# A change to a kernel

A Trainium2 kernel in Tile. Each change is traced through the code before it is run; then its result is given, and at the end why.

## The inputs

From the reference program:

~~~python
D_MODEL = 1024
BATCH = 1
SEQ = 256
DEPTH = 1
N_MIXERS = 4
NORM_EPS = 1e-6
GLA_HEADS = 4
GLA_DK = D_MODEL // 2
GLA_DV = D_MODEL
GLA_RANK = 16
GLA_TAU = 16.0
GLA_CHUNK = 64
GLA_IN = 2 * GLA_DK + 2 * GLA_DV + GLA_RANK
RWKV_HEAD = 64
RWKV_HEADS = D_MODEL // RWKV_HEAD
RWKV_DECAY_RANK = 64
RWKV_A_RANK = 64
RWKV_GATE_RANK = 128
RWKV_GN_EPS = 64e-5
RWKV_SHIFT_MIXES = 6
SB_HEADS = 16
SB_HEAD_DIM = D_MODEL // SB_HEADS
SB_BLOCK = 128
ML_HEADS = 4
ML_DK = D_MODEL // 2
ML_DV = D_MODEL
ML_CHUNK = 64
ML_IN = 2 * ML_DK + 2 * ML_DV + 2 * ML_HEADS
FFN_DIM = 2816
CONV_WIDTH = 3
ATT_HEADS = 8
ATT_HEAD_DIM = 128
KV_LATENT = 256
IDX_HEADS = 8
IDX_DIM = 64
TOPK_MAX = 256
Q_BLOCK = 128
ATT_SCALE = ATT_HEAD_DIM ** -0.5
INDEX_SCALE = (IDX_HEADS ** -0.5) * (IDX_DIM ** -0.5)
DN_HEADS = 8
DN_DK = 128
DN_DV = 128
CONV_WIDTH_2 = 4
CHUNK = 64
N_GROUPS = 4
EXPERTS_PER_GROUP = 8
N_EXPERTS = N_GROUPS * EXPERTS_PER_GROUP
EXPERT_TOPK = 2
EXPERT_FF = 512
MOE_BLOCK = 128
def setup_inputs(seed=0):
    out = dict(first_inputs(seed))
    for name, value in second_inputs(seed + 1).items():
        if name != "x":
            out[name + "_2"] = value
    return out
def setup_inputs(seed=0):
    import zlib
    import numpy as np
    out = dict(_drawn_inputs(seed))
    spreads = {}
    factors = {'l0_gla_out_norm': 2.958,
     'l0_norm2': 2.858,
     'l0_ffn_conv_b': 2.822,
     'b_ada_2': 3.515,
     'kv_norm_g_2': 7.494,
     'dn_norm_g_2': 31.643}
    for name, (base, spread) in spreads.items():
        noise = np.random.default_rng([zlib.crc32(name.encode()), seed]).standard_normal(out[name].shape)
        drawn = base * np.exp(spread * noise) if base else spread * noise
        out[name] = jnp.asarray(drawn.astype(out[name].dtype))
    for name, factor in factors.items():
        out[name] = (out[name] * factor).astype(out[name].dtype)
    return out
~~~

## The kernel

This version passes the check below. Parts that the changes do not touch are left out, as marked.

~~~python
import itertools
from contextlib import ExitStack
import numpy as np
import concourse.bass as bass
import concourse.tile as tile
from concourse import mybir
F32 = mybir.dt.float32
F32R = mybir.dt.float32r
I32 = mybir.dt.int32
AF = mybir.ActivationFunctionType
ALU = mybir.AluOpType
AX = mybir.AxisListType.X
# ... lines 13 to 17 left out
CAP = 64
NRAW, NHI, NLO = 6, 4, 4
# ... lines 20 to 28 left out
    same = (s // 64) == (t // 64)
# ... lines 30 to 44 left out
    for tb in range(2):
# ... lines 46 to 55 left out
    return np.ascontiguousarray(np.concatenate(arrs, axis=1))
# ... lines 57 to 75 left out
def build(tc, I, out, dbg=None):
# ... lines 77 to 79 left out
def _build(ctx, tc, nc, I, out, dbg):
    pe, act, dve, pool = nc.tensor, nc.scalar, nc.vector, nc.gpsimd
    keep = ctx.enter_context(tc.tile_pool(name="keep", bufs=1))
    wp = ctx.enter_context(tc.tile_pool(name="wp", bufs=3))
    resp = ctx.enter_context(tc.tile_pool(name="resp", bufs=2))
    xsp = ctx.enter_context(tc.tile_pool(name="xsp", bufs=1))
    smp = ctx.enter_context(tc.tile_pool(name="smp", bufs=4))
    pm = ctx.enter_context(tc.tile_pool(name="pm", bufs=4, space=PSUM))
    ps = ctx.enter_context(tc.tile_pool(name="ps", bufs=4, space=PSUM))
# ... lines 89 to 92 left out
    def bank(pool_=None, name="bank"):
        p = ps if pool_ is None else pool_
        return p.tile([128, 512], F32, tag="b", name=name)
# ... lines 96 to 98 left out
    rp = rstk.enter_context(tc.tile_pool(name="early", bufs=1, side="right", reuse_waits="tile"))
# ... lines 100 to 119 left out
    def C(n):
        o, s = C_COLS[n]
        return cst[:, o:o + s] if o < N_KEEP else cst2[:, o - N_KEEP:o - N_KEEP + s]
# ... lines 123 to 128 left out
    ident = C("ident")
    def row(n, pl, eng=None, **kw):
        r = pl.tile([128, 1024], F32, name="row_" + n, **kw)
        i = R_NAMES.index(n)
        (eng or pool).dma_start(out=r, in_=I["rows"][i * 1024:(i + 1) * 1024].partition_broadcast(128))
# ... lines 134 to 136 left out
    def wload(src, kn, cn):
        raw = wp.tile([128, kn, cn], F32, tag="raw", name="raw", bufs=NRAW)
# ... lines 139 to 157 left out
        for ct in range(-(-ncols // 256)):
# ... lines 159 to 169 left out
    def linA_(xs, w, K, c0, sink, head=1, tail=1, fine=1):
        xh, xl = xs
        KT = K // 128
        for ct in range(2):
# ... lines 174 to 181 left out
            for i, (k0, kn) in enumerate(tiles):
                held.append((k0, kn) + wload(kslice(w, k0, kn, c0 + ct * 512, 512), kn, 512))
                last = i == len(tiles) - 1
# ... lines 185 to 188 left out
                for tb in range(2):
                    for c in range(n):
                        cs = slice(c * 512 // n, (c + 1) * 512 // n)
# ... lines 192 to 215 left out
    def xtile(slot, dt=F32, name="xt", shape=(8, 256)):
        return xsp.tile([128] + list(shape), dt, tag=f"x{slot}", name=name)
    def split_pair(h, l):
        return xtile(h, F32R, "xh"), xtile(l, F32R, "xl")
    def tsplit_block(src, tb, xs, scale=1.0, kqs=(0, 1)):
# ... lines 221 to 260 left out
    def norm_split(src, g, tmp, tb, xs, r):
        for c in range(2):
            cs = slice(c * 512, (c + 1) * 512)
# ... lines 264 to 271 left out
    for tb in range(2):
# ... lines 273 to 282 left out
    def ada(m, kk):
        raw = wp.tile([128, 1024], F32, tag="raw", name="raw_a", bufs=NRAW)
# ... lines 285 to 288 left out
        with tc.issue_after(lo_last[0]):
            cs = condT[:, kk:kk + 1]
# ... lines 291 to 344 left out
    def spread(src, n, ct, p=None):
# ... lines 346 to 351 left out
    def spread_to(out, src, n):
        for ct in range(2):
            act.activation(out=out[:, ct * 512:(ct + 1) * 512], in_=spread(src, n, ct), func=AF.Copy)
        return out
# ... lines 356 to 359 left out
    with gla:
# ... lines 361 to 390 left out
        for tb in range(2):
# ... lines 392 to 395 left out
        for tb in range(2):
# ... lines 397 to 420 left out
        ki, ke = en, ed
# ... lines 422 to 425 left out
        after = mm_last[0]
        scT = g4([2, 4, 128], "scT")
        ket = g4([2, 4, 128], "ket")
        for tb in range(2):
# ... lines 430 to 444 left out
        after = mm_last[0]
        S = [None] * 4
        og = []
        for tb in range(2):
            og.append(g4([1024], "og"))
            for h in range(4):
# ... lines 451 to 454 left out
                for half in range(2):
                    n = tb * 2 + half
                    rs = slice(half * 64, half * 64 + 64)
                    if n > 0:
                        pe.matmul(o[rs], lhsT=qd[:, h, n * 64:(n + 1) * 64], rhs=S[h], start=False, stop=True,
                                  skip_group_check=True)
# ... lines 461 to 473 left out
        for tb in range(2):
# ... lines 475 to 491 left out
    with tc.tile_pool(reuse_waits="tile", name="ffn", bufs=2) as fp:
# ... lines 493 to 503 left out
        for tb in range(2):
            xn = xn2[tb]
            act.activation(out=xn[:, c0], in_=xn[:, c0], func=AF.Identity, scale=r2[tb])
# ... lines 507 to 510 left out
        with tc.issue_after(pow_last[0]):
# ... lines 512 to 518 left out
        with tc.issue_after(iv):
# ... lines 520 to 523 left out
        def conv(p, c, ch, cw, cb, o):
            wv = V(cw).rearrange("p (j c) -> p j c", j=3)
            act.activation(out=o, in_=p[:, c], func=AF.Identity, scale=wv[:, 2, ch:ch + 1], bias=V(cb)[:, ch:ch + 1])
# ... lines 527 to 530 left out
        for i in range(11):
            gu = {}
            def sink(nm, cw, cb):
                def f(ct, p):
                    o = fp.tile([128, 2, 256], F32, tag=nm, name=nm)
                    for c in range(2):
                        conv(p, c, i * 2 + c, cw, cb, o[:, c])
                    gu[nm] = o
# ... lines 539 to 546 left out
            act.activation(out=hh[:, i * 2:i * 2 + 2], in_=g, func=AF.Copy)
            dve.tensor_tensor(out=hl[:, i * 2:i * 2 + 2], in0=g, in1=hh[:, i * 2:i * 2 + 2].bitcast(F32), op=ALU.subtract)
# ... lines 549 to 561 left out
        with tc.issue_after(lo_last[0]):
# ... lines 563 to 567 left out
        for tb in range(2):
# ... lines 569 to 583 left out
    x2 = xp
    with tc.issue_after(lo_last[0]):
        for tb in range(2):
            dve.scalar_tensor_tensor(out=x2[:, tb], in0=xp[:, tb], scalar=rx[tb], in1=x2r, op0=ALU.mult, op1=ALU.mult)
    tap("x2", x2)
    hst.close()
    adas.close()
    dstk = ExitStack()
    dst = dstk.enter_context(tc.tile_pool(reuse_waits="tile", name="second", bufs=1))
    dnk = ExitStack()
    dnp = dnk.enter_context(tc.tile_pool(reuse_waits="tile", name="dn", bufs=1))
    sbc = ExitStack()
# ... lines 596 to 603 left out
    def sink_g(t):
        def f(ct, tb, p):
            act.activation(out=t[:, tb, ct * 512:(ct + 1) * 512], in_=p, func=AF.Tanh, scale=0.5)
# ... lines 607 to 616 left out
    def sink_sm(ct, p):
        act.activation(out=kidx[0:64], in_=p[0:64, 0], func=AF.Copy)
        act.activation(out=smT[64:96], in_=p[64:96, 0], func=AF.Copy)
# ... lines 620 to 623 left out
    for tb in range(2):
        pe.transpose(p[:, tb * 32:tb * 32 + 32], smT[64:96, tb * 128:(tb + 1) * 128], ident[64:96, 64:96])
# ... lines 626 to 628 left out
    pv = p.rearrange("p (t c) -> p t c", t=2)
    for k0 in range(0, 8, 4):
        hi, lo = wload(kslice(w, k0, 4, 1024, 256), 4, 256)
        for tb in range(2):
            for k in range(4):
                ts = slice(tb * 128, (tb + 1) * 128)
                mm3(pv[:, tb], xsh[0][:, k0 + k, ts], xsh[1][:, k0 + k, ts], hi[:, k], lo[:, k], k0 + k + tb == 0, k0 + k == 7,
                    skip_group_check=True)
    for tb in range(2):
# ... lines 638 to 642 left out
    pv = p.rearrange("p (c t) -> p c t", c=2)
    for c in range(2):
        for tb in range(2):
            pe.transpose(pv[:, c, tb * 128:(tb + 1) * 128], kv[:, tb, c * 128:(c + 1) * 128], ident)
    act.activation(out=kvh, in_=pv, func=AF.Copy)
    dve.tensor_tensor(out=kvl, in0=pv, in1=kvh.bitcast(F32), op=ALU.subtract)
    qidx = q4(name="qidx")
    linB(xsh, w, 1280, 512, lambda ct, p: act.activation(out=qidx[:, ct * 2:ct * 2 + 2], in_=p, func=AF.Copy))
# ... lines 651 to 653 left out
    for tb in range(2):
        Sk = 128 * (tb + 1)
        acc = sb.tile([128, 256], F32, tag="iacc", name="iacc", bufs=2)
        for h in range(8):
            pr = slice((h % 2) * 64, (h % 2) * 64 + 64)
            p = bank()
            pe.matmul(p[:, :Sk], lhsT=qidx[pr, h // 2, tb * 128:(tb + 1) * 128], rhs=kidx[pr, :Sk], start=True, stop=True)
# ... lines 661 to 667 left out
        cau = C(f"cau{tb}")[:, :Sk]
# ... lines 669 to 681 left out
        mb.append(m)
    cqk.append(xtile(0, name="cqk1"))
    cvs = xtile(1, name="cvs")
    def dn_conv(hg, *others):
# ... lines 686 to 688 left out
        for i, (nm, base) in enumerate((("q", 0), ("k", 8), ("v", 16))):
            o = cv[nm]
            def sink(ct, p, i=i, o=o, base=base):
                wv = V("cvw").rearrange("p (j c) -> p j c", j=4)
                for c in range(2):
                    ch = base + hg * 4 + ct * 2 + c
                    oc = o[:, ct * 2 + c]
                    act.activation(out=oc, in_=p[:, c], func=AF.Copy, scale=wv[:, 3, ch:ch + 1])
# ... lines 697 to 705 left out
                for h in range(2):
                    for tb in range(2):
                        pe.transpose(h4(p)[:, h * 2 + tb], o2[:, h, tb * 128:(tb + 1) * 128], ident)
                jv = h4(junk()[:, :512])
                for h in range(2):
                    for tb in range(2):
                        act.activation(out=jv[:, h * 2 + tb], in_=h4(p)[:, h * 2 + tb], func=AF.Square, scale=128.0 ** 0.5 if i == 0 else 1.0,
                                       accum_out=ssq[:, i, tb, ct * 2 + h:ct * 2 + h + 1])
            convs.append(linB_(xsh, w, 1864 + (base + hg * 4) * 128, 512, sink))
# ... lines 715 to 727 left out
    act.activation(out=zb, in_=zb, func=AF.Exp, scale=-1.0)
    act.activation(out=zb, in_=zb, func=AF.Ln, bias=1.0)
    dve.scalar_tensor_tensor(out=gg, in0=za, scalar=0.0, in1=zb, op0=ALU.max, op1=ALU.add)
    ea = sb.tile([128, 8], F32, name="ea")
    with tc.issue_after(ia):
        act.activation(out=ea, in_=SV("alog"), func=AF.Exp)
    dve.scalar_tensor_tensor(out=gg, in0=gg, scalar=-1.0, in1=b8(ea), op0=ALU.mult, op1=ALU.mult)
    be = s16("be")
    act.activation(out=be, in_=bv, func=AF.Exp, scale=-1.0)
# ... lines 737 to 740 left out
    pv = p[:, 0:32].rearrange("p (t c) -> p t c", t=2)
    for tb in range(2):
        pe.matmul(pv[:, tb, 0:8], lhsT=C("u"), rhs=gg[:, tb], start=True, stop=True)
        pe.matmul(pv[:, tb, 8:16], lhsT=C("blk"), rhs=gg[:, tb], start=True, stop=True)
# ... lines 745 to 749 left out
    dve.tensor_tensor(out=eT, in0=GL, in1=G, op=ALU.subtract)
# ... lines 751 to 759 left out
    for n in range(2):
        dve.tensor_tensor(out=wgb[n], in0=wr, in1=gbt[:, n, :, None].to_broadcast([128, 8, 36]), op=ALU.mult)
        dve.tensor_reduce(out=wgs[:, n], in_=wgb[n].rearrange("p k c -> p c k"), op=ALU.add, axis=AX)
    pe.matmul(p[:, 0:72], lhsT=C("ones"), rhs=wgs.rearrange("p n c -> p (n c)"), start=True, stop=True)
    dve.tensor_copy(out=wst, in_=p[:, 0:72].rearrange("p (n c) -> p n c", n=2))
    sbc.close()
    sbc = ExitStack()
    sb = sbc.enter_context(tc.tile_pool(reuse_waits="tile", name="dnb", bufs=1))
    def dtile(shape, name, bufs=1):
        return sb.tile([128] + list(shape), F32, tag=name, name=name, bufs=bufs)
    def turned(src):
        p = bank()
        for h in range(4):
            pe.transpose(h4(p)[:, h], src[:, h:h + 1].to_broadcast([128, 128]), ident)
        return p
    def dn_prep_a(hg, cv, ssq):
# ... lines 776 to 793 left out
        for tb in range(2):
# ... lines 795 to 798 left out
            dve.tensor_tensor(out=dt, in0=h4(pg), in1=bc4(G[:, tb, hs]), op=ALU.subtract)
            dve.tensor_tensor(out=dt, in0=dt, in1=C("neg")[:, None, :].to_broadcast([128, 4, 128]), op=ALU.add)
# ... lines 801 to 826 left out
        dve.tensor_copy(out=W, in_=C("i16").rearrange("p (a b) -> p a b", a=16)[0:64])
        for i in range(1, 16):
            dve.tensor_tensor(out=tmp[:, 0:i, 0:i], in0=nB[:, 0:i, i:i + 1].to_broadcast([64, i, i]), in1=W[:, 0:i, 0:i], op=ALU.mult)
            dve.tensor_reduce(out=W[:, i, 0:i], in_=tmp[:, 0:i, 0:i].rearrange("p j c -> p c j"), op=ALU.add, axis=AX)
# ... lines 831 to 834 left out
    def dn_prep_b(hg, d, others, n):
# ... lines 836 to 842 left out
        for tb in range(2):
            ts = slice(tb * 128, (tb + 1) * 128)
            p = bank()
            for h in range(4):
                pe.transpose(h4(p)[:, h], ck[:, h, ts], ident)
# ... lines 848 to 850 left out
            for h in range(4):
                pe.transpose(h4(p)[:, h], cvv[:, h, ts], ident)
# ... lines 853 to 856 left out
        for tb in range(2):
            p = bank()
            for h in range(4):
                with tc.issue_after(mm_last[0]):
                    pe.transpose(h4(p)[:, h], Tm[:, tb, h], ident)
            act.activation(out=TT[:, tb], in_=h4(p), func=AF.Copy)
        for l in (4, 5):
# ... lines 864 to 868 left out
            for tb in range(2):
                am = dtile((4, 128), "am", 2)
                pool.tensor_tensor(out=am, in0=AT[:, tb], in1=C(f"m{l}")[:, None, :].to_broadcast([128, 4, 128]), op=ALU.mult)
                X = dtile((4, 128), "X", 2)
# ... lines 873 to 876 left out
                act.activation(out=hv(X, 0), in_=pb_(px), func=AF.Copy)
                Xs.append(X)
            for tb in range(2):
                X = Xs[tb]
# ... lines 881 to 883 left out
                if l < 5:
# ... lines 885 to 887 left out
                    dve.tensor_tensor(out=hv(Tm[:, tb], 0), in0=hv(Tm[:, tb], 0), in1=pb_(pt), op=ALU.subtract)
                dve.tensor_tensor(out=hv(TT[:, tb], 1), in0=hv(TT[:, tb], 1), in1=pb_(py), op=ALU.subtract)
        for tb in range(2):
# ... lines 891 to 893 left out
            act.activation(out=nwT[:, tb], in_=h4(p), func=AF.Copy, scale=-1.0)
        d.update(ktl=ktl, vb=vb, TT=TT, nwT=nwT)
    def dn_chunks(hg, d):
# ... lines 897 to 899 left out
        for n in range(4):
            tb, half = n // 2, n % 2
            rs = slice(half * 64, half * 64 + 64)
            if half == 0:
                vn = dtile((4, 128), "vn", 2)
                pov, pvv = h4(bank()), h4(bank())
                for h in range(4):
                    pe.matmul(pvv[:, h], lhsT=TT[:, tb, h], rhs=vb[:, tb, h], start=h == 0, stop=False, skip_group_check=True)
            if n > 0:
                for h in range(4):
                    pe.matmul(pvv[rs, h], lhsT=nwT[:, tb, h, rs], rhs=St[:, h], start=False, stop=True, skip_group_check=True)
            act.activation(out=vn[rs], in_=pvv[rs], func=AF.Copy)
# ... lines 912 to 921 left out
            def inter(start):
                for h in range(4):
                    pe.matmul(pov[rs, h], lhsT=qd[:, h, n * 64:(n + 1) * 64], rhs=St[:, h], start=start and h == 0, stop=False, skip_group_check=True)
            if tb == 1:
                inter(True)
            if half == 1:
                for h in range(4):
                    pe.matmul(pov[:, h], lhsT=qkT[:, tb, h], rhs=vn[:, h], start=tb == 0 and h == 0, stop=tb == 1, skip_group_check=True)
# ... lines 930 to 933 left out
            if half == 1:
# ... lines 935 to 939 left out
                dve.tensor_reduce(out=ms, in_=jv, op=ALU.add, axis=AX)
# ... lines 941 to 953 left out
    def sink_qa(ct, p):
        act.activation(out=qa[:, ct * 2:ct * 2 + 2], in_=p, func=AF.Copy)
    kth, vat = [], []
    def kv_():
        wuk, wuv = (I[n][0].rearrange("h (k p) d -> p (h k) d", p=128) for n in ("w_uk_2", "w_uv_2"))
        for hp in range(4):
            if hp % 2 == 0:
                hi, lo = wload(wuk[:, hp * 4:hp * 4 + 8], 8, 128)
                kth.append(dst.tile([128, 4, 256], F32, tag="qkT", name="kth", bufs=2))
# ... lines 963 to 969 left out
            act.activation(out=kth[hp // 2][:, (hp % 2) * 2:(hp % 2) * 2 + 2], in_=pv, func=AF.Copy)
            yield
        vt = xtile(2, name="vat", shape=(2, 1024))
        vat.extend([vt[:, 0], vt[:, 1]])
        for ct in range(2):
# ... lines 975 to 977 left out
            for tb in range(2):
# ... lines 979 to 983 left out
                act.activation(out=vat[tb][:, ct * 512:(ct + 1) * 512], in_=p, func=AF.Copy)
# ... lines 985 to 994 left out
    for tb in range(2):
# ... lines 996 to 1004 left out
    sbc = ExitStack()
# ... lines 1006 to 1008 left out
    for pr in range(NE // 2):
        for nm in ("w_gate_2", "w_up_2"):
            for j in range(2):
                for e in range(2):
                    plist.append((pr, nm, e, j, I[nm][0, 2 * pr + e, j * 512:(j + 1) * 512, :].rearrange("(p k) n -> p (k n)", k=4)))
        if pr:
            for j in range(2):
                for e in range(2):
                    plist.append((pr - 1, "w_down_2", e, j, I["w_down_2"][0, 2 * pr - 2 + e, j * 256:(j + 1) * 256, :].rearrange("(p k) n -> p (k n)", k=2)))
        if pr == NE // 2 - 1:
            for c in range(2):
                for e in range(2):
                    plist.append((pr, "w_down_2", e, 2 + c, I["w_down_2"][0, 2 * pr + e, :, c * 512:(c + 1) * 512].rearrange("(j p k) n -> p j k n", j=2, k=2)))
        ahead.append(len(plist))
    plist.insert(FIRST, plist.pop(EP))
    plist.insert(FIRST, plist.pop(EP))
    ahead[0] = max(ahead[0], FIRST + 1)
    lohi = [(wp, t, NLO) for i in range(NLO) for t in ("lo", "hi")]
# ... lines 1027 to 1033 stand in the diff
        if i in (FIRST - 1, FIRST):
            cyc.append((("pf", "early", 3), ("pf", "early", 3) if i == FIRST else half.pop(0)[1]))
            if i < FIRST:
                half.append((i, cyc[-1][1]))
            continue
        big.sort(key=lambda t: t[0])
        if big[0][0] <= half[1][0]:
            cyc.append(big.pop(0)[1])
            big.append((i, cyc[-1]))
        else:
            cyc.append((half.pop(0)[1], half.pop(0)[1]))
            half += [(i, t) for t in cyc[-1]]
    wt = {}
    cnt = [0]
    piece_last = [None]
    def load(d, s):
        with tc.issue_after(piece_last[0]) if piece_last[0] else ExitStack():
            piece_last[0] = nc.sync.dma_start(out=d, in_=s).ins
    def wpiece(n=1):
        for _ in range(n):
            if cnt[0] == len(plist):
                return
            pr, nm, e, j, src = plist[cnt[0]]
            slot = cyc[cnt[0]]
            cnt[0] += 1
            ks = 2 if nm == "w_down_2" and j < 2 else 4
            if len(slot) == 2:
                parts = []
                for pl, tg, bf in slot:
                    pl = mp if pl == "pf" else pl
                    parts.append(pl.tile([128, 1024], F32, tag=tg, name="wmoe", bufs=bf))
            else:
                pl, tg, bf = slot
                pl = mp if pl == "pf" else pl
                t = pl.tile([128, 2048], F32, tag=tg, name="wmoe", bufs=bf)
                parts = [t[:, 0:1024], t[:, 1024:2048]] if nm == "w_down_2" and j >= 2 else [t]
            n = ks // len(parts)
            for i, t in enumerate(parts):
                tv = t.rearrange("p (k n) -> p k n", k=n)
                if nm == "w_down_2" and j >= 2:
# ... lines 1074 to 1076 left out
                for k in range(n):
                    if nm == "w_down_2" and j >= 2:
                        wt[pr, nm, e, i * n + k, j - 2] = tv[:, k]
                    else:
                        wt[pr, nm, e, j * ks + i * n + k] = tv[:, k]
    yatt = xtile(1, F32R, "yatth"), sb.tile([128, 8, 256], F32R, name="yattl")
    def att_p(tb, hp):
# ... lines 1084 to 1087 left out
        pv = p[:, :2 * Sk].rearrange("p (h t) -> p h t", h=2)
# ... lines 1089 to 1094 left out
        dve.tensor_reduce(out=mx, in_=s, op=ALU.max, axis=AX)
        dve.tensor_scalar(out=mx, in0=mx, scalar1=-1.0, scalar2=None, op0=ALU.mult)
        sums = smp.tile([128, 2], F32, tag="sums", name="sums")
        for h in range(2):
            act.activation(out=s[:, h], in_=s[:, h], func=AF.Exp, bias=mx[:, h:h + 1], accum_out=sums[:, h:h + 1])
# ... lines 1100 to 1103 left out
    def att_y(tb, hp, s):
# ... lines 1105 to 1107 left out
        pv = p[:, :2 * Sk].rearrange("p (k h t) -> p k h t", h=2, k=tb + 1)
        for kc in range(tb + 1):
            for h in range(2):
                pe.transpose(pv[:, kc, h], s[:, h, kc * 128:(kc + 1) * 128], ident)
        pT = q4((128, 2, 2, 128), name="pT", bufs=2)
        act.activation(out=pT[:, :tb + 1], in_=pv, func=AF.Copy)
        p = bank()
        pv = p[:, :256].rearrange("p (h t) -> p h t", h=2)
# ... lines 1116 to 1120 left out
        act.activation(out=oh, in_=pv, func=AF.Copy)
        dve.tensor_tensor(out=ol, in0=pv, in1=oh.bitcast(F32), op=ALU.subtract)
    steps = [(tb, hp) for tb in range(2) for hp in range(4)]
    pend = []
    for st in steps:
        pend.append(st + (att_p(*st),))
# ... lines 1127 to 1132 left out
    for _ in linA_(ydn, I["w_br_dn_2"][0], 1024, 0, sink_b(g1_, False)):
        if cnt[0] < NPE:
            wpiece()
    for i, _ in enumerate(linA_(yatt, I["w_br_att_2"][0], 1024, 0, sink_b(mg, True))):
        if i in BA:
            with tc.issue_after(raw_last[0]):
# ... lines 1139 to 1141 left out
    ctx2 = ctx.enter_context(ExitStack())
    mp = ctx2.enter_context(tc.tile_pool(reuse_waits="tile", name="moe", bufs=2))
    xsm = split_pair(1, 2)
    for tb in range(2):
        tsplit_block(mg[:, tb], tb, xsm, scale=0.5)
    gt1 = spread_to(mp.tile([128, 1024], F32, name="gt1", tag="xg", bufs=1), rowsT, 0)
    gbi = mp.tile([128, 2, 2, 4], F32, name="gbi", bufs=1)
    for n in range(2):
        pool.dma_start(out=gbi[:, n], in_=rowscr[5 + n].rearrange("(q p k) -> p q k", q=2, k=4))
    def mt(shape, name):
        return mp.tile([128] + list(shape), F32, name=name, bufs=1)
    lst = [smp.tile([128, 4, 6], F32, tag="bnst", name="bnst") for _ in range(2)]
    v3 = resp.tile([128, 2, 1024], F32, tag="res", name="v3")
    v3T = mp.tile([128, 8, 256], F32, tag="pf", name="v3T", bufs=NPF)
    plg = [bank() for _ in range(2)]
    late = []
    def sink_o(c, tb, p):
# ... lines 1159 to 1161 left out
        for old in list(late):
            with tc.issue_after(mm_last[0]):
                if next(old, 0) == 0:
                    late.remove(old)
        dve.tensor_tensor(out=v3[:, tb, s], in0=p, in1=gt1[:, s], op=ALU.mult)
        dve.tensor_tensor(out=v3[:, tb, s], in0=x2[:, tb, s], in1=v3[:, tb, s], op=ALU.add)
        for q in range(c, c + n, 256):
            dve.bn_stats(out=lst[tb][:, q // 256], in_=v3[:, tb, q:q + 256])
        def more():
            p = bank()
            pv = p.rearrange("p (k t) -> p k t", k=4)
            for i, k in enumerate(ks):
                pe.transpose(pv[:, i], v3[:, tb, k * 128:(k + 1) * 128], ident)
            act.activation(out=v3T[:, ks[0]:ks[-1] + 1, tb * 128:(tb + 1) * 128], in_=pv[:, 0:len(ks)], func=AF.Copy)
            yield 1
            for k in ks:
                pe.matmul(plg[tb][:, 0:36], lhsT=v3T[:, k, tb * 128:(tb + 1) * 128], rhs=wgb[0][:, k], start=k == 0, stop=k == 7)
        late.append(more())
    linA(xsm, I["w_out_2"][0], 1024, 0, sink_o, tail=TAIL, fine=FINE)
    for old in late[::-1]:
        next(old, 0)
    for old in late:
        for _ in old:
            pass
    wpiece(N1 - cnt[0])
    def lstat(st):
        mvv = smp.tile([128, 2], F32, tag="bnmv", name="bnmv")
        dve.bn_aggr(out=mvv, in_=st)
        return mvv[:, 0:1], rsqrt(mvv[:, 1:2], 1e-5, 1)
# ... lines 1191 to 1203 stand in the diff
        nm = smp.tile([128, 1], F32, tag="nm", name="nm")
# ... lines 1205 to 1215 stand in the diff
        dve.tensor_reduce(out=kx[:, tb:tb + 1], in_=kg, op=ALU.max, axis=AX)
        dve.tensor_scalar(out=kg, in0=kg, scalar1=kx[:, tb:tb + 1], scalar2=-BIG, op0=ALU.is_lt, op1=ALU.mult)
        dve.tensor_tensor(out=e.rearrange("p (g e) -> p g e", g=4), in0=l[:, 4:36].rearrange("p (g e) -> p g e", g=4),
                          in1=kg[:, :, None].to_broadcast([128, 4, 8]), op=ALU.add)
        dve.max(out=m8[:, tb], in_=e)
        dve.scalar_tensor_tensor(out=ke[:, tb], in0=e, scalar=m8[:, tb, 1:2], in1=C("io32"), op0=ALU.is_ge, op1=ALU.mult)
# ... lines 1222 to 1229 stand in the diff
        i = pe.matmul(p[:, 0:32], lhsT=C("lall"), rhs=sel[:, tb], start=tb == 0, stop=True)
        dve.scalar_tensor_tensor(out=pos[:, tb], in0=sel[:, tb], scalar=-1000.0, in1=p[:, 0:32], op0=ALU.mult, op1=ALU.add)
        return i.ins
    def onehots(g, tb):
        return dve.tensor_tensor(out=dms[g][:, tb], in0=pos[:, tb, 4 * g:4 * g + 4, None].to_broadcast([128, 4, 64]),
                                 in1=C("io64")[:, None, :].to_broadcast([128, 4, 64]), op=ALU.is_equal).ins
    chain = [None]
    def inorder(f, *a, **k):
        with tc.issue_after(chain[0]) if chain[0] else ExitStack():
            i = f(*a, **k).ins
        if started:
# ... lines 1241 to 1250 stand in the diff
        return mp.tile([128, 2, 4, 64], F32R, tag="dm", name="dm", bufs=1)
    dms = {0: dtile_()}
    picked = [bank(pm) for _ in range(4)]
    route(0)
    onehots(0, 0)
    for ff in range(4):
        pick(pk(picked, ff), 0, ff, 0)
    with tc.issue_after(route(1)):
        for ff in range(4, 8):
            pick(pk(picked, ff), 0, ff, 0)
    idm = onehots(0, 1)
    for ff in range(8):
        pick(pk(picked, ff), 0, ff, 1)
    Gm = mt([2, 32], "Gm")
    Gp = mp.tile([128, 2, 16, 4], F32R, name="Gp", bufs=1)
    def gates():
        eg = mt([2, 4], "eg")
        m1, m2 = m8[:, :, 0], m8[:, :, 1]
        dve.tensor_tensor(out=eg, in0=lg[:, :, 0:4], in1=bt(mg_, 4), op=ALU.subtract)
        act.activation(out=eg, in_=eg, func=AF.Exp)
        gp_ = mt([2], "gp")
        dve.tensor_reduce(out=gp_, in_=eg, op=ALU.add, axis=AX)
        p2 = mt([2], "p2")
        dve.tensor_tensor(out=p2, in0=m2, in1=m1, op=ALU.subtract)
        act.activation(out=p2, in_=p2, func=AF.Exp)
        ee = el
        dve.tensor_tensor(out=ee, in0=el, in1=bt(m1, 32), op=ALU.subtract)
        act.activation(out=ee, in_=ee, func=AF.Exp)
        dve.tensor_tensor(out=ee, in0=ee, in1=sel, op=ALU.mult)
        g1 = mt([2], "g1")
        dve.scalar_tensor_tensor(out=g1, in0=p2, scalar=1.0, in1=gp_, op0=ALU.add, op1=ALU.mult)
        dve.reciprocal(out=g1, in_=g1)
        dve.tensor_tensor(out=Gm, in0=ee, in1=bt(g1, 32), op=ALU.mult)
        for tb in range(2):
            v = Gm[:, tb].rearrange("p (r e) -> p r e", e=2)
            dve.tensor_copy(out=Gp[:, tb, :, 0:2], in_=v)
            dve.tensor_tensor(out=Gp[:, tb, :, 2:4], in0=v, in1=Gp[:, tb, :, 0:2].bitcast(F32), op=ALU.subtract)
        tap("Gm", Gm)
    def gather(g):
        if g:
# ... lines 1291 to 1297 stand in the diff
                p = bank()
                pf_ = [p[:, 0:256], p[:, 256:512]]
                for i in range(2):
                    for tb in range(2):
                        pick(pf_[i], g, ff + i, tb)
            pv = pk(picked, ff) if g == 0 else pf_[ff % 2]
            g_, b_ = (gbi[:, n, ff // 4, ff % 4:ff % 4 + 1] for n in range(2))
            if ff % 2:
# ... lines 1306 to 1314 stand in the diff
        for q in range(2):
            for tb in range(2):
                d = dm[:, tb, 2 * q:2 * q + 2].bitcast(F32).rearrange("p e c -> p (e c)")
                inorder(pe.transpose, pv[:, q, tb], d, ident)
        for q in range(2):
# ... lines 1320 to 1344 stand in the diff
        def wdyn(src):
            t = mp.tile([128, 512], F32, tag="dm", name="wdyn", bufs=1)
            pool.dma_start(out=t, in_=src)
            return t
        o = early("ov")
        started.clear()
        chain[0] = None
        a, hk, hT = o[:, 0:512], o[:, 512:640], h4(o[:, 512:1024])
        nover = nc.values_load(novi[0:1, 0:1], min_val=0, max_val=1024)
        with tc.If(nover > 0):
            with tc.For_i(0, NE, 1) as e:
                for tb in range(2):
                    for nm in ("w_gate_2", "w_up_2"):
                        gu = bank()
# ... lines 1359 to 1366 stand in the diff
                            act.activation(out=a, in_=gu, func=AF.Silu)
                        else:
                            dve.tensor_tensor(out=a, in0=a, in1=gu, op=ALU.mult)
                    p = bank()
                    pv = p.rearrange("p (k t) -> p k t", k=4)
                    for k in range(4):
                        pe.transpose(pv[:, k], a[:, k * 128:(k + 1) * 128], ident)
                    act.activation(out=hT, in_=pv, func=AF.Copy)
                    py = [bank() for _ in range(2)]
                    for kk in range(4):
                        for ct, cs in enumerate(halves):
                            t = wdyn(I["w_down_2"][0, bass.ds(e, 1), kk * 128:(kk + 1) * 128, cs].rearrange("o p n -> p (o n)"))
                            pe.matmul(py[ct], lhsT=hT[:, kk], rhs=t, start=kk == 0, stop=kk == 3)
                    for ct, cs in enumerate(halves):
                        dve.scalar_tensor_tensor(out=a, in0=py[ct], scalar=gov[:, tb, bass.ds(e, 1)], in1=gt2[:, cs], op0=ALU.mult, op1=ALU.mult)
                        pe.matmul(yps[tb][ct], lhsT=ident, rhs=a, start=False, stop=False, skip_group_check=True)
# ... lines 1383 to 1385 left out
    def early(name):
        return mp.tile([128, 1024], F32, tag="early", name=name, bufs=3)
    def four():
        return early("few").rearrange("p (a n) -> p a n", a=4)
    def gate_up(pr, xg):
        gps = {}
        off = pr % 2 * 128
        for nm in ("w_gate_2", "w_up_2"):
            p = bank()
            for k in range(8):
                for e in range(2):
                    inorder(pe.matmul, p[e * 64:e * 64 + 64], lhsT=xg[:, k, off + e * 64:off + e * 64 + 64], rhs=wt[pr, nm, e, k], start=k == 0, stop=k == 7)
            gps[nm] = p
            if nm == "w_gate_2":
                while late_:
                    late_.pop(0)()
        if pr == 0:
            hst_.append(early("hsT").rearrange("p (a n) -> p a n", a=2))
        hs_ = hst_[0][:, 0]
        act.activation(out=hs_, in_=gps["w_gate_2"], func=AF.Silu)
        dve.tensor_tensor(out=hs_, in0=hs_, in1=gps["w_up_2"], op=ALU.mult)
        return hs_
    def turn(hs_, last=False):
        p = bank()
        pv = p.rearrange("p (k t) -> p k t", k=4)
        for k in range(4):
            inorder(pe.transpose, pv[:, k], hs_[:, k // 2 * 256 + k % 2:k // 2 * 256 + 256:2], ident)
        hT = mp.tile([128, 4, 128], F32, tag="xg", name="hT", bufs=1) if last else h4(hst_[0][:, 1])
        act.activation(out=hT, in_=pv, func=AF.Copy)
        return hT
# ... lines 1416 to 1435 stand in the diff
    def stats(c):
        for tb in range(2):
            dve.bn_stats(out=fst[tb][:, c], in_=yps[tb][c])
    def ending():
        for c in range(2):
            stats(c)
        mrs = [lstat(fst[tb]) for tb in range(2)]
        nm1 = smp.tile([128, 1], F32, tag="nm", name="nm1")
        dve.scalar_tensor_tensor(out=nm1, in0=mrs[1][0], scalar=-1.0, in1=mrs[1][1], op0=ALU.mult, op1=ALU.mult)
        for c, cs in enumerate(halves):
            act.activation(out=fin[:, 1, cs], in_=yps[1][c], func=AF.Identity, scale=mrs[1][1], bias=nm1)
# ... lines 1447 to 1458 stand in the diff
    def down_end(pr, hT, cT, gs, pl, hTl, cTl, gsl):
        q = pr % 2
        yp = [bank() for _ in range(2)]
        for k in range(4):
            for e in range(2):
# ... lines 1464 to 1475 stand in the diff
        for c, yl in enumerate(yls):
            for k in range(4):
                for e in range(2):
                    es = slice(e * 64, e * 64 + 64)
                    inorder(pe.matmul, yl[es], lhsT=hTl[:, k, es], rhs=wt[pl, "w_down_2", e, k, c], start=k == 0, stop=k == 3)
# ... lines 1481 to 1506 stand in the diff
                for tb in range(2):
                    spread(rowsT, 5, ct, yps[tb][ct])
            gt2 = spread_to(early("gt2"), rowsT, 1)
        if pr == RES:
            for ct in range(2):
                pa = spread(rowsT, 4, ct)
                few = four()
# ... lines 1514 to 1520 stand in the diff
            fin = spare([2, 1024], F32, "fin")
            ending()
            overflow()
            break
# ... lines 1525 to 1531 stand in the diff
RA, RB = 5, 2
TA, TB = 1, 2
BA, AHD = (0, 2), 3
TAIL, ZH, FP_, ZP_, NB0, NB1, FINE = 1, 2, 3, 3, 11, 15, 2
def pack(inputs):
    g = lambda n: np.asarray(inputs[n])
    def fm(a, n):
        return a.reshape(-1, n, 128).transpose(2, 0, 1).reshape(128, -1)
    cw = g("l0_ffn_conv_w")
    cb = g("l0_ffn_conv_b")[None]
    vec = np.concatenate([fm(cw[:, :FF], 22), fm(cw[:, FF:], 22), fm(cb[:, :FF], 22), fm(cb[:, FF:], 22),
                          fm(g("conv_w_2")[0], 24), fm(g("c_2"), 8), fm(g("b_ada_2"), 48), fm(g("final_norm"), 8),
                          fm(g("ln_g_2")[0, 0], 8), fm(g("ln_b_2")[0, 0], 8)], axis=1)
    rows = np.concatenate([g("l0_norm1"), g("l0_gla_out_norm"), g("l0_norm2"), g("ln_g_2")[0, 1], g("ln_b_2")[0, 1]])
    svec = np.concatenate([g("kv_norm_g_2")[0], g("dn_norm_g_2")[0], g("a_log_2")[0], g("dt_bias_2")[0]])
    wup = np.concatenate([g("l0_gla_w_alpha_up"), g("l0_gla_b_alpha")[None]], axis=0)
# ... lines 1548 to 1553 left out
    wr = np.concatenate([g("w_route_grp_2")[0], g("w_route_exp_2")[0]], axis=1)
# ... lines 1555 to 1564 left out
    arrays, I = {}, {}
    for n, a in pack(inputs).items():
        arrays[f"in_{n}_dram"] = a
        I[n] = nc.dram_tensor(f"in_{n}_dram", a.shape, mybir.dt.from_np(a.dtype), kind="ExternalInput").ap()
# ... lines 1569 to 1573 left out
~~~

## The check

Each version is built for the chip and then run in the instruction-level simulator with its race detector on. The run must end, and the outputs must be finite and agree with the reference within bounds. A version can fail by a data race, a semaphore race, a deadlock, NaN or inf, wrong values, a read of memory that it has not written, or a refusal by the build. The simulator fills memory that was never written with NaN and refuses most reads of bytes that still belong to an earlier tile. Tile gives a tile its slot at its first write; tiles of one tag take their slots in the order in which the code first writes them, while other ready work may be reordered; a deadlock over slots is found when the kernel is built. The race detector takes semaphore waits and drains, with what follows from them, as order. Queue order serves between TensorE's matmuls and transposes, except in the row-tile case below; on another engine it does not order a compute instruction's write after an earlier compute instruction's read, whatever the distance. It also counts as data races, when nothing orders them, two engines on one PSUM bank and 32-partition quadrant, reads included; two matmuls from different row tiles of one tiling mode into one bank and quadrant; and two Pool instructions in which different Q7 cores both read or both write the same 16 partitions, the cores being counted from each operand's start partition. A wait on an engine's compute instruction covers its earlier compute instructions. Most reads of SBUF or PSUM bytes last written under another tensor's name are refused, padding included.

## Change 1, to the kernel above

~~~diff
--- before.py
+++ after.py
@@ -1027,7 +1027,7 @@
     ring = [("pf", "half", 1)] + [(wp, "raw", NRAW)] * RA + lohi[:RB] + [(wp, "raw", NRAW)] * (NRAW - RA) + lohi[RB:]
     pf, pe_, res_ = ("pf", "pf", NPF), (pre, "pe", NPE), (resp, "res", 2)
     x_ = [(xsp, f"x{i}", 1) for i in (0, 3)]
-    big = [(k - 100, t) for k, t in enumerate([pe_] * NPE + [x_[1], x_[0]] + [pf] * (NPF - 1))] + [(k - 50, t) for k, t in enumerate([pf, res_])] + [(52, res_)]
+    big = [(k - 100, t) for k, t in enumerate([pe_] * NPE + [x_[1], x_[0]] + [pf] * (NPF - 1))] + [(k - 50, t) for k, t in enumerate([(xsp, "x2", 1), res_, pf, res_])]
     half = [(k - 80, t) for k, t in enumerate(ring)]
     cyc = []
     for i in range(len(plist)):
@@ -1191,13 +1191,12 @@
     halves = [slice(0, 512), slice(512, 1024)]
     lg = mt([2, 36], "lg")
     mrs = []
-    n3 = v3
     bt = lambda ap, n: ap[:, :, None].to_broadcast([128, 2, n])
     mg_, kg_, kx = mt([2], "mg_"), mt([2, 4], "kg_"), mt([2], "kx")
     el, m8, ke, k8 = mt([2, 32], "el"), mt([2, 8], "m8"), mt([2, 32], "ke"), mt([2, 8], "k8")
     sel, pos = mt([2, 32], "sel"), mt([2, 32], "pos")
     sel_last = [None]
-    n3h, n3l = (xtile(i, F32R, nm, (2, 2, 4, 128)) for i, nm in ((1, "n3h"), (2, "n3l")))
+    n3 = xtile(1, F32, "n3", (2, 2, 4, 128))
     pkq = lambda ap: ap.rearrange("p (c k) -> p k c", k=4)
     def route(tb):
         m, r = lstat(lst[tb])
@@ -1205,11 +1204,9 @@
         dve.scalar_tensor_tensor(out=nm, in0=m, scalar=-1.0, in1=r, op0=ALU.mult, op1=ALU.mult)
         l = lg[:, tb]
         dve.scalar_tensor_tensor(out=l, in0=wst[:, 0], scalar=nm, in1=wst[:, 1], op0=ALU.mult, op1=ALU.add)
-        with ExitStack():
-            dve.scalar_tensor_tensor(out=l, in0=plg[tb][:, 0:36], scalar=r, in1=l, op0=ALU.mult, op1=ALU.add)
+        dve.scalar_tensor_tensor(out=l, in0=plg[tb][:, 0:36], scalar=r, in1=l, op0=ALU.mult, op1=ALU.add)
         for q, cs in enumerate(halves):
-            act.activation(out=n3[:, tb, cs], in_=v3[:, tb, cs], func=AF.Identity, scale=r, bias=nm)
-            act.activation(out=n3h[:, tb, q], in_=pkq(n3[:, tb, cs]), func=AF.Copy)
+            act.activation(out=n3[:, tb, q], in_=pkq(v3[:, tb, cs]), func=AF.Identity, scale=r, bias=nm)
         kg, e = kg_[:, tb], el[:, tb]
         dve.tensor_reduce(out=mg_[:, tb:tb + 1], in_=l[:, 0:4], op=ALU.max, axis=AX)
         dve.scalar_tensor_tensor(out=kg, in0=l[:, 0:4], scalar=mg_[:, tb:tb + 1], in1=C("io4"), op0=ALU.is_ge, op1=ALU.mult)
@@ -1222,8 +1219,6 @@
         dve.scalar_tensor_tensor(out=ke[:, tb], in0=e, scalar=m8[:, tb, 1:2], in1=ke[:, tb], op0=ALU.is_gt, op1=ALU.add)
         dve.max(out=k8[:, tb], in_=ke[:, tb])
         sel_last[0] = dve.tensor_scalar(out=sel[:, tb], in0=ke[:, tb], scalar1=k8[:, tb, 1:2], scalar2=None, op0=ALU.is_ge).ins
-        for q, cs in enumerate(halves):
-            dve.tensor_tensor(out=n3l[:, tb, q], in0=pkq(n3[:, tb, cs]), in1=n3h[:, tb, q].bitcast(F32), op=ALU.subtract)
         p = bank()
         if tb:
             pe.matmul(p[:, 0:32], lhsT=C("ones"), rhs=sel[:, 0], start=True, stop=False)
@@ -1241,10 +1236,8 @@
             chain[0] = i
     started = []
     def pick(pv, g, ff, tb):
-        q, k = ff // 4, ff % 4
-        for i, n in enumerate((n3h, n3l)):
-            inorder(pe.matmul, pv, lhsT=n[:, tb, q, k], rhs=dms[g][:, tb].rearrange("p e c -> p (e c)"),
-                    start=tb == 0 and i == 0 and ff % 2 == 0, stop=tb == 1 and i == 1, skip_group_check=True)
+        inorder(pe.matmul, pv, lhsT=n3[:, tb, ff // 4, ff % 4], rhs=dms[g][:, tb].bitcast(F32).rearrange("p e c -> p (e c)"),
+                start=tb == 0 and ff % 2 == 0, stop=tb == 1, skip_group_check=True)
     def pk(p, ff):
         return p[ff // 2][:, ff % 2 * 256:ff % 2 * 256 + 256]
     def dtile_():
@@ -1291,7 +1284,6 @@
             dms[g] = dtile_()
             for tb in range(2):
                 onehots(g, tb)
-        dm = dms[g]
         xg = mp.tile([128, 8, 256], F32, tag="xg", name="xg", bufs=1)
         for ff in range(8):
             if g and ff % 2 == 0:
@@ -1306,9 +1298,9 @@
                 dve.tensor_scalar(out=xg[:, ff], in0=pv, scalar1=g_, scalar2=b_, op0=ALU.mult, op1=ALU.add)
             else:
                 act.activation(out=xg[:, ff], in_=pv, func=AF.Identity, scale=g_, bias=b_)
-        if g == 0:
-            with tc.issue_after(idm):
-                gates()
+        return xg
+    def givers(g):
+        dm = dms[g]
         p, pg = bank(), bank()
         pv = p.rearrange("p (q t c) -> p q t c", q=2, t=2)
         pgv = pg[:, 0:8].rearrange("p (q h e) -> p q e h", q=2, h=2)
@@ -1320,25 +1312,16 @@
             for tb in range(2):
                 d = dm[:, tb, 2 * q:2 * q + 2].rearrange("p e c -> p (e c)")
                 inorder(pe.matmul, pg[:, 4 * q:4 * q + 4], lhsT=d, rhs=Gp[:, tb, 2 * g + q], start=tb == 0 and q == 0, stop=tb == 1, skip_group_check=True)
-        cT = mp.tile([128, 2, 2, 128], F32R, tag="cT", name="cT", bufs=2)
+        cT = mp.tile([128, 2, 2, 128], F32, tag="cT", name="cT", bufs=2)
         act.activation(out=cT, in_=pv, func=AF.Copy)
         gs = mp.tile([128, 2], F32, tag="gs", name="gs", bufs=2)
         for e in range(2):
             es = slice(e * 64, e * 64 + 64)
             dve.tensor_reduce(out=gs[es], in_=pgv[es, :, e], op=ALU.add, axis=AX)
-        return xg, cT, gs
+        return cT, gs
     NP = NE // 2
-    xg, cT, gs = gather(0)
-    gov = ke
-    dve.tensor_scalar(out=gov, in0=pos, scalar1=CAP - 1000.0, scalar2=None, op0=ALU.is_ge)
-    dve.tensor_tensor(out=gov, in0=gov, in1=sel, op=ALU.mult)
-    nov = mt([1], "nov")
-    dve.tensor_reduce(out=nov, in_=gov.rearrange("p t e -> p (t e)"), op=ALU.add, axis=AX)
-    p = bank()
-    pe.matmul(p[0:1, 0:2], lhsT=nov, rhs=C("ones")[:, 0:2], start=True, stop=True)
-    novi = mp.tile([1, 1], I32, name="novi", bufs=1)
-    dve.tensor_copy(out=novi, in_=p[0:1, 0:1])
-    dve.tensor_tensor(out=gov, in0=gov, in1=Gm, op=ALU.mult)
+    xg = gather(0)
+    gates()
     normT = mp.tile([16, 128], F32, name="normT", bufs=1)
     pool.dma_start(out=normT, in_=I["rows"][3072:5120].rearrange("(q c) -> q c", q=16))
     def overflow():
@@ -1359,8 +1342,7 @@
                         for f in range(8):
                             t = wdyn(I[nm][0, bass.ds(e, 1), f // 4 * 512:f // 4 * 512 + 512, :].rearrange("o (p k) n -> p (o k) n", k=4)[:, f % 4])
                             p = bank()
-                            for i, n in enumerate((n3h, n3l)):
-                                pe.matmul(p[:, 0:128], lhsT=n[:, tb, f // 4, f % 4].bitcast(F32), rhs=ident, start=i == 0, stop=i == 1)
+                            pe.transpose(p[:, 0:128], n3[:, tb, f // 4, f % 4], ident)
                             act.activation(out=hk, in_=p[:, 0:128], func=AF.Identity, scale=gbi[:, 0, f // 4, f % 4:f % 4 + 1], bias=gbi[:, 1, f // 4, f % 4:f % 4 + 1])
                             pe.matmul(gu, lhsT=hk, rhs=t, start=f == 0, stop=f == 7)
                         if nm == "w_gate_2":
@@ -1416,20 +1398,17 @@
     late_ = []
     def down(pr, hT, cT, gs):
         q = pr % 2
+        y = early("y").rearrange("p (a n) -> p a n", a=2)
         for c, cs in enumerate(halves):
             yp = bank()
             for k in range(4):
                 for e in range(2):
                     es = slice(e * 64, e * 64 + 64)
                     inorder(pe.matmul, yp[es], lhsT=hT[:, k, es], rhs=wt[pr, "w_down_2", e, k][:, cs], start=k == 0, stop=k == 3)
-            dve.scalar_tensor_tensor(out=yp, in0=yp, scalar=gs[:, q:q + 1], in1=gt2[:, cs], op0=ALU.mult, op1=ALU.mult)
-            y2 = mp.tile([128, 2, 512], F32R, tag="early", name="y2", bufs=3)
-            act.activation(out=y2[:, 0], in_=yp, func=AF.Copy)
-            dve.tensor_tensor(out=y2[:, 1], in0=yp, in1=y2[:, 0].bitcast(F32), op=ALU.subtract)
-            def combine(c=c, y2=y2):
+            dve.scalar_tensor_tensor(out=y[:, c], in0=yp, scalar=gs[:, q:q + 1], in1=gt2[:, cs], op0=ALU.mult, op1=ALU.mult)
+            def combine(c=c):
                 for tb in range(2):
-                    for i in range(2):
-                        inorder(pe.matmul, yps[tb][c], lhsT=cT[:, q, tb], rhs=y2[:, i], start=False, stop=False, skip_group_check=True)
+                    inorder(pe.matmul, yps[tb][c], lhsT=cT[:, q, tb], rhs=y[:, c], start=False, stop=False, skip_group_check=True)
             late_.append(combine)
             if c == 1:
                 late_.pop(0)()
@@ -1447,12 +1426,12 @@
         for tb, c in ((1, 0), (0, 0), (0, 1), (1, 1)):
             v, cs = fin[:, tb, halves[c]], halves[c]
             if tb == 0:
-                dve.scalar_tensor_tensor(out=v, in0=yps[tb][c], scalar=mrs[tb][0], in1=lgb[0][:, cs], op0=ALU.subtract, op1=ALU.mult)
-                dve.scalar_tensor_tensor(out=v, in0=v, scalar=mrs[tb][1], in1=lgb[1][:, cs], op0=ALU.mult, op1=ALU.add)
+                dve.scalar_tensor_tensor(out=v, in0=yps[tb][c], scalar=mrs[tb][0], in1=lgb[:, 0, cs], op0=ALU.subtract, op1=ALU.mult)
+                dve.scalar_tensor_tensor(out=v, in0=v, scalar=mrs[tb][1], in1=lgb[:, 1, cs], op0=ALU.mult, op1=ALU.add)
             else:
                 eng = (pool, dve)[c]
-                eng.tensor_tensor(out=v, in0=v, in1=lgb[0][:, cs], op=ALU.mult)
-                eng.tensor_tensor(out=v, in0=v, in1=lgb[1][:, cs], op=ALU.add)
+                eng.tensor_tensor(out=v, in0=v, in1=lgb[:, 0, cs], op=ALU.mult)
+                eng.tensor_tensor(out=v, in0=v, in1=lgb[:, 1, cs], op=ALU.add)
             nc.sync.dma_start(out=out[0, tb * 128:(tb + 1) * 128, cs], in_=v)
     def spare(shape, dt, name):
         return pre.tile([128] + shape, dt, tag="pe", name=name, bufs=NPE)
@@ -1464,12 +1443,9 @@
                 es = slice(e * 64, e * 64 + 64)
                 for c, cs in enumerate(halves):
                     inorder(pe.matmul, yp[c][es], lhsT=hT[:, k, es], rhs=wt[pr, "w_down_2", e, k][:, cs], start=k == 0, stop=k == 3)
-        ys = []
+        y = spare([2, 512], F32, "y")
         for c, cs in enumerate(halves):
-            dve.scalar_tensor_tensor(out=yp[c], in0=yp[c], scalar=gs[:, q:q + 1], in1=gt2[:, cs], op0=ALU.mult, op1=ALU.mult)
-            ys.append(spare([2, 512], F32R, "y2e"))
-            act.activation(out=ys[c][:, 0], in_=yp[c], func=AF.Copy)
-            dve.tensor_tensor(out=ys[c][:, 1], in0=yp[c], in1=ys[c][:, 0].bitcast(F32), op=ALU.subtract)
+            dve.scalar_tensor_tensor(out=y[:, c], in0=yp[c], scalar=gs[:, q:q + 1], in1=gt2[:, cs], op0=ALU.mult, op1=ALU.mult)
         few = spare([4, 256], F32, "few")
         ql = pl % 2
         yls = [bank() for _ in range(2)]
@@ -1481,26 +1457,41 @@
                 if c == 0 and k == 1:
                     for cc in range(2):
                         for tb in range(2):
-                            for i in range(2):
-                                inorder(pe.matmul, yps[tb][cc], lhsT=cT[:, q, tb], rhs=ys[cc][:, i], start=False, stop=False, skip_group_check=True)
+                            inorder(pe.matmul, yps[tb][cc], lhsT=cT[:, q, tb], rhs=y[:, cc], start=False, stop=False, skip_group_check=True)
             for d in range(2):
                 s = slice(d * 256, d * 256 + 256)
                 dve.scalar_tensor_tensor(out=few[:, 2 * c + d], in0=yl[:, s], scalar=gsl[:, ql:ql + 1], in1=gt2[:, c * 512 + d * 256:c * 512 + d * 256 + 256], op0=ALU.mult, op1=ALU.mult)
         for c in range(2):
             for tb in range(2):
                 for d in range(2):
-                    inorder(pe.matmul, yps[tb][c][:, d * 256:d * 256 + 256], lhsT=cTl[:, ql, tb].bitcast(F32), rhs=few[:, 2 * c + d], start=False, stop=True, skip_group_check=True)
+                    inorder(pe.matmul, yps[tb][c][:, d * 256:d * 256 + 256], lhsT=cTl[:, ql, tb], rhs=few[:, 2 * c + d], start=False, stop=True, skip_group_check=True)
     todo = None
     started.append(1)
     for pr in range(NP):
         last = pr == NP - 1
         while cnt[0] < ahead[pr]:
             wpiece()
-        if last:
-            lgb = [spread_to(wp.tile([128, 1024], F32, tag="raw", name="lgb", bufs=NRAW), normT, n) for n in range(2)]
-        hs_, back = gate_up(pr, xg), (cT, gs)
+        hs_ = gate_up(pr, xg)
+        if pr == 0:
+            cT, gs = givers(0)
+            gov = ke
+            dve.tensor_scalar(out=gov, in0=pos, scalar1=CAP - 1000.0, scalar2=None, op0=ALU.is_ge)
+            dve.tensor_tensor(out=gov, in0=gov, in1=sel, op=ALU.mult)
+            nov = mt([1], "nov")
+            dve.tensor_reduce(out=nov, in_=gov.rearrange("p t e -> p (t e)"), op=ALU.add, axis=AX)
+            p = bank()
+            inorder(pe.matmul, p[0:1, 0:2], lhsT=nov, rhs=C("ones")[:, 0:2], start=True, stop=True)
+            novi = mp.tile([1, 1], I32, name="novi", bufs=1)
+            dve.tensor_copy(out=novi, in_=p[0:1, 0:1])
+            dve.tensor_tensor(out=gov, in0=gov, in1=Gm, op=ALU.mult)
+        back = cT, gs
+        if pr == NP - 2:
+            lgb = spare([2, 1024], F32, "lgb")
+            for n in range(2):
+                spread_to(lgb[:, n], normT, n)
         if pr % 2 and not last:
-            xg, cT, gs = gather(pr // 2 + 1)
+            xg = gather(pr // 2 + 1)
+            cT, gs = givers(pr // 2 + 1)
         if pr == 1:
             yps = [[bank(pm) for _ in range(2)] for _ in range(2)]
             for ct in range(2):
@@ -1514,7 +1505,8 @@
                 for tb in range(2):
                     for q in range(0, 512, 256):
                         ax = few[:, tb * 2 + q // 256]
-                        dve.tensor_tensor(out=ax, in0=n3[:, tb, ct * 512 + q:ct * 512 + q + 256], in1=pa[:, q:q + 256], op=ALU.mult)
+                        dve.tensor_tensor(out=ax.rearrange("p (c k) -> p c k", k=4), in0=n3[:, tb, ct, :, q // 4:q // 4 + 64].rearrange("p k c -> p c k"),
+                                          in1=pa[:, q:q + 256].rearrange("p (c k) -> p c k", k=4), op=ALU.mult)
                         inorder(pe.matmul, yps[tb][ct][:, q:q + 256], lhsT=ident, rhs=ax, start=False, stop=False, skip_group_check=True)
         if last:
             down_end(*todo, pr, turn(hs_, True), *back)
@@ -1525,7 +1517,7 @@
         if todo is not None:
             down(*todo)
         todo = pr, turn(hs_), *back
-NPE, NPF, N1 = 6, 3, 19
+NPE, NPF, N1 = 6, 3, 20
 GR, GR2 = 0, 3
 RES = 4
 FIRST, EP = 11, 2
~~~

### Trace

1. Hunks in order.
- h1: `big` gains slot `(xsp,"x2",1)` at key -50; `res_` -49, `pf` -48, `res_` -47 (the second was key 52).
- h2: `n3 = v3` removed; `n3h/n3l` replaced by `n3`, F32, tag x1, shape (2,2,4,128).
- h3: route writes `n3[:,tb,q]` from `pkq(v3)` in one activation; `v3` is no longer overwritten.
- h4: the `n3l` subtract is removed.
- h5: `pick` becomes one F32 matmul with `dms.bitcast(F32)`.
- h6, h7: `gather` is split into `gather` and `givers`; `gates()` moves out.
- h8: `cT` becomes F32; the `gov`/`novi` block leaves; `gather(0); gates()`.
- h9: overflow uses `pe.transpose` of `n3`.
- h10: `down` writes one F32 `y` of tag early.
- h11: `lgb[:, n, cs]` indexing.
- h12, h13: `down_end` uses one `y` of tag pe; bitcasts dropped; `givers(0)` and the `gov` block go after `gate_up(0)`; `lgb` moves to tag pe at pr = NP-2.
- h14: the RES read of `n3` is permuted.
- h15: N1 becomes 20.

2. Values of `n3`. `pkq` gives [p,k,c] = v3[q·512 + c·4 + k], so `n3[:,tb,q,k,c]` is normalised feature q·512+4c+k, the layout `n3h` had. Input and output are both [128,4,128]; ScalarE reads SBUF with a step of 4. `gbi` is loaded as "(q p k) -> p q k", which pairs partition c with feature q·512+4c+k. RES: `n3[:,tb,ct,:,q//4:q//4+64]` as "p c k" yields feature ct·512 + 4(q/4+c') + k = ct·512+q+4c'+k. For q=256, c runs 64..127 and the features are 256..511. `ax` and `pa` use "(c k)" with k=4, so all three agree elementwise. `in1` is the only PSUM input. Closed.

3. `pick` flags. Group 0: bank `picked[ff//2]`; ff=0,tb=0 has start, clearing the bank; ff=1,tb=0 overwrites columns 256..511 with clear bits; tb=1 accumulates on both. ff 4..7 behave alike. For g>0, `pick(pf_[i], g, ff+i, tb)`: start only at i=0,tb=0. The Trainium skill, "PSUM — Partial Sum Buffer", lists this idiom: first_mm on the first matmul in the bank, disjoint columns. Both operands are F32. The one-hot values 0/1 read identically through the bitcast, which the transposes in `givers` already apply to `dm`.

4. Overflow transpose. Input `n3[:,tb,f//4,f%4]` is [128,128] F32, output F32 PSUM `p[:,0:128]`; it equals n.T, as the former identity matmul did. `novi` and `gov` are assigned at pr 0 in the enclosing function, before `overflow()` at pr 15.

5. Slot x2. Does the weight tile wait for a reader that needs the weight? The last earlier tile of x2 is `xsm`'s low half (`split_pair(1, 2)`), read only by `linA(xsm, …)`, which is traced before `wpiece(N1 - cnt[0])`. No later `xtile(2)` is printed now. 2048 F32 = 8 KiB equals the (8,256) tile, so no growth. `n3` in x1 is also 8 KiB.

6. Replay of `cyc`. Keys: pe×6 (-100..-95), x3, x0, pf×2 (-92,-91); `half` starts at -80. plist holds 8 + 15·12 + 4 = 192 pieces; ahead[0] = 12, ahead[pr] = 8+12pr, ahead[15] = 192.
- i=0..9: pe×6, x3, x0, pf, pf.
- i=10: early + `half` tag; i=11: early twice.
- `half` then holds 14 entries (6 raw, 8 lo/hi), keys -79..-66, all below -50: i=12..18 take seven pairs. At i=18 half[1] is -66.
- i=19: x2. It was pf before; N1=20 includes it in the batch before routing.
- i=20 res, i=21 pf, i=22 res, then pe from i=23 in least-recent order.

7. Pieces 21 and 22. Piece 21 takes the third pf slot, held by `v3T` until the `plg` matmuls, which precede route. Pieces 20 and 22 are traced at pr=2 (ahead[2]=32). One res slot holds `x2`'s tile, last read in `sink_o`; the other holds `v3`. Formerly `v3` was read at RES=4, hence key 52. Its readers now are the add and `bn_stats` in `sink_o`, the transposes in `more`, and route's activation; RES and overflow read `n3`. Both slots free before pr 0. No cycle.

8. Pieces 12..19. The two `insert(FIRST, pop(EP))` moves are unchanged, so 0..11 cover pr 0 and 12..19 are pr 1 gate/up and pr 0 down. Piece 19 is pr 0's last down piece, read by `down(0)` at pr 1. Loading it before routing only moves it earlier on the chained sync queue; its wait is for `linA`, which needs no later piece.

9. Tag early, 3 slots. Pieces 10, 11a, 11b are released by `gate_up(0)`; `hsT` is written after those matmuls; `gt2` at pr 1; one slot remains. `down` formerly needed two tiles through that slot; now one `y`. `y[:,0]` is combined at `c == 1`, `y[:,1]` in the next `gate_up` via `late_`. The next `y` is first written after that. `few` at pr 4 follows `gate_up(4)`, which drains `late_`; `y` of `down(3)` waits for the RES matmuls, earlier in the chain. At pr 15 `gate_up` drains `down(13)`'s combine; `ov` then gets the slot.

10. Tag dm, 1 slot. `dms[0]` is last read in `givers(0)` at pr 0; `gather(1)` writes `dms[1]` at pr 1. `givers(0)` needs `Gp`, written by `gates()` beforehand. `gov = ke` overwrites after route's reads; `Gm`, `sel`, `pos` are all written. `back` is taken after `givers(0)` and before the next `givers`. `cT` with 2 slots: group 1 is written at pr 1; group 2 at pr 3 waits for group 0's last combine, from `down(1)`, drained in `gate_up(3)` just before.

11. Banks. At pr 0 `gate_up` takes two of the four ps banks, freed by Silu and multiply; `givers` takes two; `nov`'s bank reuses a freed one. Its matmul joins the chain behind `givers`, and its DVE inputs need nothing later.

12. Tag pe, 6 slots, at the end. New users: `lgb` (pr 14), `y`, `few`, `fin`: four tiles, against four before (two `y2e`, `few`, `fin`). `lgb` is held to the end, leaving five. The cycle has 14 big slots and 8 pairs (16 halves with the re-added one, count 15, so 7 pairs): 14 + 7.5, about 21.5 pieces. Correction noted: roughly 21 to 22 pieces per round, the six pe slots adjacent. Rounds of pe start near 23, 44, 66, 87, 109, 130, 152, 173. At pr 14, pieces up to 175 are traced; those near 173..175 are pr 13's down weights, read in `down(13)` after `lgb`'s write. The other pe slots hold pieces near 155..157, pr 13 gate weights, already consumed, so `lgb` gets a slot. Pieces near 176..178 (pr 15 gate) then need three slots: two free, the third freed by `down(13)` at pr 14, whose weights were loaded earlier. `gate_up(15)` frees them for `y`, `few`, `fin`. The exact phase is estimated; a shift of a few pieces still leaves `down(13)` independent of later loads. Whether pool slots are picked freely under `reuse_waits`, the Trainium skill does not say.

13. Forecast. Layouts, PSUM flags and first writers agree, and space does not grow. The riskiest access is `lgb = spare(...)` holding a pe slot from pr 14, with the res pieces 20 and 22 next; the latter are closed by the removal of `n3 = v3`, the former by `down(13)` releasing its slots before pr 15's loads need them. A pass is expected; a slot deadlock is the residual risk.

Verdict before the run: it passes the check (chance of passing: 72 in 100).

### Result

The version passed the check. It also gave the right result on a Trainium2 chip.

## Why change 1 passed

A near version deadlocked:

~~~text
DeadlockException: Deadlock detected!
Tile bank_9350 (needed by I-9351, InstMatmult from kernel.py::1234) is waiting for a slot of tag 'b' of pool 'ps' (bufs=4); all of that tag's slots are held by bank_9325, bank_9331, bank_9338, bank_9344.
Tile lgb_9324 (needed by I-9330, InstActivation from kernel.py::354) is waiting for a slot of tag 'raw' of pool 'wp' (bufs=6); all of that tag's slots are held by wmoe_9282, wmoe_9298, wmoe_9299, wmoe_9302, wmoe_9303, wmoe_9306.
If the tiles on a line above must be live at the same time, raise bufs= for their tag or give some of them another tag.
  line 1560, in kernel: with tile.TileContext(nc) as tc:
~~~

From that version to this one:

~~~diff
--- before.py
+++ after.py
@@ -1427,10 +1427,10 @@
             v, cs = fin[:, tb, halves[c]], halves[c]
             if tb == 0:
-                dve.scalar_tensor_tensor(out=v, in0=yps[tb][c], scalar=mrs[tb][0], in1=lgb[0][:, cs], op0=ALU.subtract, op1=ALU.mult)
-                dve.scalar_tensor_tensor(out=v, in0=v, scalar=mrs[tb][1], in1=lgb[1][:, cs], op0=ALU.mult, op1=ALU.add)
+                dve.scalar_tensor_tensor(out=v, in0=yps[tb][c], scalar=mrs[tb][0], in1=lgb[:, 0, cs], op0=ALU.subtract, op1=ALU.mult)
+                dve.scalar_tensor_tensor(out=v, in0=v, scalar=mrs[tb][1], in1=lgb[:, 1, cs], op0=ALU.mult, op1=ALU.add)
             else:
                 eng = (pool, dve)[c]
-                eng.tensor_tensor(out=v, in0=v, in1=lgb[0][:, cs], op=ALU.mult)
-                eng.tensor_tensor(out=v, in0=v, in1=lgb[1][:, cs], op=ALU.add)
+                eng.tensor_tensor(out=v, in0=v, in1=lgb[:, 0, cs], op=ALU.mult)
+                eng.tensor_tensor(out=v, in0=v, in1=lgb[:, 1, cs], op=ALU.add)
             nc.sync.dma_start(out=out[0, tb * 128:(tb + 1) * 128, cs], in_=v)
     def spare(shape, dt, name):
@@ -1472,6 +1472,4 @@
         while cnt[0] < ahead[pr]:
             wpiece()
-        if last:
-            lgb = [spread_to(wp.tile([128, 1024], F32, tag="raw", name="lgb", bufs=NRAW), normT, n) for n in range(2)]
         hs_ = gate_up(pr, xg)
         if pr == 0:
@@ -1488,4 +1486,8 @@
             dve.tensor_tensor(out=gov, in0=gov, in1=Gm, op=ALU.mult)
         back = cT, gs
+        if pr == NP - 2:
+            lgb = spare([2, 1024], F32, "lgb")
+            for n in range(2):
+                spread_to(lgb[:, n], normT, n)
         if pr % 2 and not last:
             xg = gather(pr // 2 + 1)
~~~

The fragile place is the slot of `lgb`. The deciding rule comes from the check and the message: a tile waits at its first write for a free slot of its tag.

Replayed by hand, the big slots of `cyc` have period 21 from piece 19 on. Pieces 170..175 take `pe`, and the six `raw` slots go to pieces 180, 184 (two), 185 (two) and 186, matching six `wmoe` holders in the message. Piece 180 is read by the last `gate_up`, 184..186 by `down_end`.

The near version writes `lgb`, tag `raw`, before that `gate_up`. Its activation I-9330 has no slot. The four `spread` banks likely hold all of `ps`, and I-9351, likely `gate_up`'s first matmul, waits for one: a cycle found at build, so no program.

In the original kernel that line was safe: by the same replay (not run), four `raw` slots held pieces 174 and 175, released by `down(13)` earlier. The added `x2` slot and the earlier second `res_` shifted the rotation.

`lgb = spare([2, 1024], F32, "lgb")` under `if pr == NP - 2` stands after `gate_up(14)`, which has consumed pieces 170 and 171 and freed their `pe` slots. Later only piece 191, `y`, `few` and `fin` need `pe`.

The trace in hindsight. Step 12 decided it, on a guessed phase; its reason was wrong. `lgb`'s slot comes from `gate_up(14)` releasing pieces 170, 171.

- Step 12, "about 21.5 pieces": 21.
- Step 12, "66, 87, 109, 130, 152, 173": 65, 86, 107, 128, 149, 170, then 191.
- Step 12, "pieces near 155..157": `pe` holds 170..175.
- Step 12, "176..178 … need three slots": those take x3, x0, pf; only 191 takes `pe`.
- Step 12, "`gate_up(15)` frees them for `y`, `few`, `fin`": `gate_up(15)` reads pieces 176..183, none in `pe`; the slots come from pieces 170..175, released by `gate_up(14)` and `down(13)`.
- Step 13, "before pr 15's loads need them": pr 15 loads one `pe` piece, 191, and `gate_up(14)` already frees two slots, enough for it and `lgb`; `down(13)`'s release is needed for `y`, `few` and `fin`.
- Step 8, "12..19 are pr 1 gate/up": 12..15 are pr 1 up; its gate lies in 0..11.
- Step 6, "`half` then holds 14 entries": 15, with the `half` tag re-added at key 10; the seven pairs at 12..18 stand.

Steps 5 and 11 rested partly on left-out lines. The trace never asked why `lgb` left `raw`. The pass settles the deadlock doubt of steps 12 and 13.

To carry over. When a change adds or re-keys a slot in a least-recently-used weight rotation, replay the assignment exactly to the last trip. For each late tile sharing such a tag, check that some holder's last reader is traced before that tile's first write and needs no bank its producers hold.
